# A change to a kernel

A Trainium2 kernel in raw Bass. Each change is traced through the code before it is run; then its result is given, and at the end why.

## The inputs

From the reference program:

~~~python
D_MODEL = 1024
BATCH = 1
SEQ = 512
DEPTH = 2
N_MIXERS = 2
N_MLA = (DEPTH + 1) // 2
N_HGRN = DEPTH // 2
MLA_HEADS = 8
MLA_Q_LORA = 512
MLA_KV_LORA = 256
MLA_NOPE = 128
MLA_ROPE = 64
MLA_V = 128
ROPE_BASE = 10000.0
ATTN_BLOCK = 128
HGRN_HEADS = 8
HGRN_DK = D_MODEL // HGRN_HEADS
HGRN_DV = D_MODEL // HGRN_HEADS
HGRN_CHUNK = 32
D_FF = 4 * D_MODEL
EPS = 1e-6
DEPTH_2 = 1
HEAD_DIM = 64
DSA_HEADS = 16
DSA_KV_DIM = 64
IDX_HEADS = 8
IDX_DIM = 32
DSA_TOPK = 256
NSA_HEADS = 16
NSA_KV_HEADS = 2
NSA_GROUP = NSA_HEADS // NSA_KV_HEADS
CMP_BLOCK = 32
CMP_STRIDE = 16
SEL_BLOCK = 64
SEL_TOPN = 4
WINDOW = 512
SSD_INNER = 2 * D_MODEL
SSD_HEAD_DIM = 64
SSD_HEADS = SSD_INNER // SSD_HEAD_DIM
SSD_GROUPS = 4
SSD_HPG = SSD_HEADS // SSD_GROUPS
SSD_STATE = 128
SSD_CONV_DIM = SSD_INNER + 2 * SSD_GROUPS * SSD_STATE
CONV_WIDTH = 4
SSD_CHUNK = 128
D_FF_2 = 4 * D_MODEL
Q_BLOCK = 128
NEG = -1e30
D_IN = sum(IN_SPLITS)
_drawn_inputs = setup_inputs
def setup_inputs(seed=0):
    out = dict(first_inputs(seed))
    for name, value in second_inputs(seed + 1).items():
        if name != "x":
            out[name + "_2"] = value
    return out
def setup_inputs(seed=0):
    import zlib
    import numpy as np
    out = dict(_drawn_inputs(seed))
    spreads = {}
    factors = {'hgrn_lb_logits': 8.0,
     'norm1_g_2': 6.174,
     'dsa_q_norm_2': 8.0,
     'dsa_k_norm_2': 8.0,
     'nsa_q_norm_2': 8.0,
     'nsa_k_norm_2': 8.0,
     'nsa_cmp_pos_2': 8.0,
     'ssd_conv_b_2': 8.0,
     'ssd_d_2': 8.0,
     'ssd_norm_g_2': 8.0,
     'norm2_g_2': 4.874}
    for name, (base, spread) in spreads.items():
        noise = np.random.default_rng([zlib.crc32(name.encode()), seed]).standard_normal(out[name].shape)
        drawn = base * np.exp(spread * noise) if base else spread * noise
        out[name] = jnp.asarray(drawn.astype(out[name].dtype))
    for name, factor in factors.items():
        out[name] = (out[name] * factor).astype(out[name].dtype)
    return out
~~~

## The kernel

This version passes the check below. Parts that the changes do not touch are left out, as marked.

~~~python
from contextlib import ExitStack
import numpy as np
import concourse.bass as bass
from concourse import mybir
P = 128
F32 = mybir.dt.float32
F32R = mybir.dt.float32r
I32 = mybir.dt.int32
ALU = mybir.AluOpType
ACT = mybir.ActivationFunctionType
AX_X = mybir.AxisListType.X
T = 512
D = 1024
NT = D // P
QT = T // P
# ... lines 16 to 23 left out
CH = 32
N_CH = T // CH
NCMP = 31
SEL_N = 8
# ... lines 28 to 131 left out
        self.sq = sb("sq", 2, T)
        self.ssum = sb("ssum", T)
        self.root = sb("root", 96)
        self.inv = sb("inv", 96)
# ... lines 136 to 161 left out
        self.ps = ctx.enter_context(nc.psum_tensor("ps", [P, 8 * T], F32))
    def sem(self, name):
        if name not in self.sem_of:
            self.sem_of[name] = self.new_sem(name)
        return self.sem_of[name]
# ... lines 167 to 171 left out
    def bank(self, b, rows=slice(0, P)):
        return self.ps[rows, b * T:(b + 1) * T]
    def t(self, name, n, rows=slice(0, P), at=0):
        return self.tab[rows, TABS[name] + at:TABS[name] + at + n]
    def c(self, name, k=0, rows=slice(0, P)):
        return self.col[rows, COLS[name] + k:COLS[name] + k + 1]
# ... lines 178 to 216 left out
def round_block(act, M, b, i=None, step=0, fresh=False):
# ... lines 218 to 222 left out
    act.activation(hi, M.ring[:, b % RING, :], ACT.Copy).then_inc(M.sem("blocks_rounded"), 1)
def rest_block(dve, M, b, i=None, step=0):
# ... lines 225 to 227 left out
def wait_split(pe, M, b, i=None, step=0):
# ... lines 229 to 232 left out
def wait_block(pe, M, b, i=None, step=0):
    need = 16 * (b // RING + 1)
    pe.wait_ge(M.sem(f"weights_in{b % RING}"), need if i is None else i * (16 * step // RING) + need)
def gemm_pe(pe, M, name, tiles, per_tile, rhs, unroll, banks=4, looped=True, first_wait=None):
# ... lines 237 to 260 left out
        mm = split_matmul(pe, M, M.bank(u), b, k, y_hi[:, k, :], y_lo[:, k, :], k == 0, k == NT - 1)
# ... lines 262 to 268 left out
def gemm_split_pe(pe, M, name, tiles, per_tile, hi, lo, unroll, banks=4, first_wait=None, looped=True, base=0,
                  done=0, between={}):
    used, free = M.sem("blocks_used"), M.sem(f"{name}_free")
    def tile(i, u, wait=None):
# ... lines 273 to 293 left out
def gemm_out(eng, M, name, tiles, per_tile, unroll, banks, move, looped=True, given=False, ahead=None):
# ... lines 295 to 316 left out
def norm_act_root(act, M, name, dim):
    act.wait_ge(M.sem("norm_total"), 1 + M.past(name, "total"))
    act.activation(M.root[:, 0:QT], M.norm_bank(name)[:, 0:QT], ACT.Sqrt, bias=M.eps, scale=1.0 / dim)\
       .then_inc(M.sem("norm_root"), 1)
def norm_total_pe(pe, M, bank, src, first=True, last=True):
    for c in range(QT):
        mm = pe.matmul(bank[:, c:c + 1], src[:, c * P:(c + 1) * P], M.t("ones", 1),
                       start=(first and c == 0), stop=last, skip_group_check=True)
    return mm
def norm_spread_pe(pe, M, bank, columns):
    for c in range(QT):
        mm = pe.matmul(bank[:, c * P:(c + 1) * P], columns(c), M.t("ident", P), start=True, stop=True)
    return mm
# ... lines 330 to 332 left out
def norm_pe(pe, M, name, n):
    pe.wait_ge(M.sem("norm_summed"), n + M.past(name, "summed"))
    norm_total_pe(pe, M, M.norm_bank(name), M.ssum).then_inc(M.sem("norm_total"), 1)
# ... lines 336 to 340 left out
def norm_dve_root(dve, M, name):
    dve.wait_ge(M.sem("norm_root"), 1 + M.past(name, "root"))
    dve.reciprocal(M.inv[:, 0:QT], M.root[:, 0:QT]).then_inc(M.sem("norm_inverse"), 1)
    dve.wait_ge(M.sem("norm_spread"), 1 + M.past(name, "spread"))
# ... lines 345 to 371 left out
def att_exp_act(act, M, A, V, n, base):
    act.wait_ge(M.sem(f"{A}_masked"), base + (n + 1))
    for i in range(QT):
        s = V.p[n % 2][:, CAUSAL_AT[i]:CAUSAL_AT[i] + S_LEN[i]]
        e = act.activation(s, s, ACT.Exp, bias=V.ntop[:, n % 2, i:i + 1], scale=1.0,
                           accum_out=V.sum[:, n % 2, i:i + 1])
    e.then_inc(M.sem(f"{A}_exp"), 1)
def att_divide_dve(dve, M, A, V, n, base, gate=None):
# ... lines 380 to 402 left out
def att_out_pe(pe, M, A, V, n, base, values, bank, rows=slice(0, P)):
    pe.wait_ge(M.sem(f"{A}_kept"), base + (n + 1))
    for k in range(QT):
        mm = pe.matmul(M.ps[rows, bank * T + k * P:(bank + 1) * T], values(k),
                       V.pt[:, PT_AT[k]:PT_AT[k] + PT_LEN[k]], start=(k == 0), stop=(k == QT - 1))
# ... lines 408 to 412 left out
        self.top, self.ntop, self.sum, self.inv = [
            rest[:, 1408 + 8 * n:1416 + 8 * n].rearrange("p (a b) -> p a b", b=QT) for n in range(4)]
# ... lines 415 to 418 left out
def to_m_act(act, M, name, per_tile, unroll, banks, ahead=None):
    squared, summed = M.sem("norm_squared"), M.sem("norm_summed")
    def move(t, u):
        act.wait_ge(summed, t + (1 + M.past(name, "summed")))
        act.activation(M.sq[:, u % 2, :], M.bank(u % banks), ACT.Square).then_inc(squared, 1)
        return act.activation(tile_at(M.m, t), M.bank(u % banks), ACT.Copy)
    gemm_out(act, M, name, NT, per_tile, unroll, banks, move, looped=False, ahead=ahead)
    norm_act_root(act, M, name, D)
def to_m_dve(dve, M, name, ahead=None):
# ... lines 428 to 448 left out
        self.scale = b[:, 23, :]
# ... lines 450 to 456 left out
def rope_angles_dve(dve, M, R, waves):
# ... lines 458 to 477 left out
    if waves == 1:
        dve.nop().then_inc(M.sem("small_ready"), 1)
# ... lines 480 to 501 left out
    for rows, out in dst:
# ... lines 503 to 518 left out
def mla_pe(pe, M, R):
    def total(name, n):
        pe.wait_ge(M.sem("norm_summed"), n + M.past(name, "summed"))
        norm_total_pe(pe, M, M.norm_bank(name), M.ssum).then_inc(M.sem("norm_total"), 1)
# ... lines 523 to 543 left out
    part = lambda u, ks: part_of_tile_pe(pe, M, "mla_o", u, M.a_hi, M.a_lo, ks)
# ... lines 545 to 591 left out
    norm_total_pe(pe, M, M.norm_bank("mla_o"), M.ssum).then_inc(M.sem("norm_total"), 1)
# ... lines 593 to 595 left out
def mla_act(act, M, R):
# ... lines 597 to 602 left out
    round_block(act, M, 0, fresh=True)
    for k in range(1, NT):
        high(k)
    round_block(act, M, 1, fresh=True)
    for k in range(NT):
        if k >= 2:
            act.wait_ge(M.sem("norm_summed"), k - 1 + M.past("norm_0", "summed"))
        act.activation(M.sq[:, k % 2, :], M.h[:, k, :], ACT.Square).then_inc(M.sem("norm_squared"), 1)
# ... lines 611 to 616 left out
    def square(name, n, first, dim):
        for k in range(n):
# ... lines 619 to 621 left out
            act.activation(M.sq[:, k % 2, :], R.proj[:, first + k, :], ACT.Square).then_inc(M.sem("norm_squared"), 1)
# ... lines 623 to 644 left out
    for h in range(MLA_H):
# ... lines 646 to 653 left out
        act.activation(M.a_hi[:, h, :], M.bank(6), ACT.Copy).then_inc(M.sem("mla_y_high"), 1)
    to_m_act(act, M, "mla_o", 1, 4, 4, round_ahead(act, M))
MLA_O_AT = {4: (0,), 5: (1,), 6: (2, 3)}
def mla_dve(dve, M, R):
# ... lines 658 to 674 left out
    dve.wait_ge(M.sem("norm_root"), 1 + M.past("norm_0", "root"))
    dve.reciprocal(M.inv[:, 0:QT], M.root[:, 0:QT]).then_inc(M.sem("norm_inverse"), 1)
    rest(5)
    dve.wait_ge(M.sem("norm_spread"), 1 + M.past("norm_0", "spread"))
    dve.tensor_copy(R.scale, M.norm_bank("norm_0"))
    dve.drain()
    def project(t):
        dve.wait_ge(M.sem("blocks_used"), t + 1)
        dve.tensor_tensor(R.proj[:, t, :], M.bank(MLA_IN_BANK[t]), R.scale, ALU.mult)\
           .then_inc(M.sem("mla_in_free"), 1)
    def total(name, k):
        deferred_sum_dve(dve, M, name, k)
    def scale(name, first, n):
# ... lines 688 to 746 left out
def deferred_tile_act(act, M, norm, k, gain):
    act.activation(M.a_hi[:, k, :], M.h[:, k, :], ACT.Copy, scale=gain(k)).then_inc(M.sem("tile_rounded"), 1)
    if k >= 2:
        act.wait_ge(M.sem("norm_summed"), k - 1 + M.past(norm, "summed"))
    act.activation(M.sq[:, k % 2, :], M.h[:, k, :], ACT.Square).then_inc(M.sem("norm_squared"), 1)
# ... lines 752 to 774 left out
def norm_total_once_pe(pe, M, norm):
    pe.wait_ge(M.sem("norm_summed"), NT + M.past(norm, "summed"))
    norm_total_pe(pe, M, M.norm_bank(norm), M.ssum).then_inc(M.sem("norm_total"), 1)
def split_norm_dve(dve, M, name, src, gain, hi, lo, before=None):
    def scale(k):
# ... lines 780 to 792 left out
def split_norm_act(act, M, name, hi):
    for k in range(SPLIT_NORMS[name]):
        act.wait_ge(M.sem("tile_scaled"), k + 1 + scaled_before(name))
        act.activation(hi(k), M.sq[:, k % 2, :], ACT.Copy).then_inc(M.sem("tile_rounded"), 1)
    act.wait_ge(M.sem("norm_scaled"), SPLIT_NORMS[name] + M.past(name, "scaled"))
def split_input_dve(dve, M, name, gain, lo, before=None):
# ... lines 799 to 817 left out
def mlp_pe(pe, M, name, norm, a_lo):
    total = lambda: norm_total_once_pe(pe, M, norm)
    spread = lambda: norm_root_pe(pe, M, norm)
    for part in range(2):
# ... lines 822 to 826 left out
        elif part == 0:
            gemm_split_pe(pe, M, f"{name}_up0", HALF, 1, hi, lo, 4, first_wait=wait_scaled(pe, M, norm),
                          between={1: total, 2: spread})
# ... lines 830 to 838 left out
def half_total_pe(pe, M, bank, src, half, first=True, last=True):
    for c in (2 * half, 2 * half + 1):
        mm = pe.matmul(M.bank(bank)[:, c:c + 1], src[:, c * P:(c + 1) * P], M.t("ones", 1),
                       start=(first and c == 2 * half), stop=last, skip_group_check=True)
# ... lines 843 to 845 left out
        mm = pe.matmul(M.bank(bank)[:, c * P:(c + 1) * P], M.inv[:, c:c + 1].broadcast_to([P, P]), M.t("ident", P),
                       start=True, stop=True)
# ... lines 848 to 852 left out
def half_inverse_dve(dve, M, name, half):
    c = slice(2 * half, 2 * half + 2)
    dve.wait_ge(M.sem("norm_root"), half + 1 + M.past(name, "root"))
    dve.reciprocal(M.inv[:, c], M.root[:, c]).then_inc(M.sem("norm_inverse"), 1)
def down_tail_pe(pe, M, name):
# ... lines 858 to 867 left out
    def total(half):
        pe.wait_ge(M.sem("norm_summed"), NT + half + M.past(branch, "summed"))
        half_total_pe(pe, M, BRANCH_BANK[half], M.ssum, half).then_inc(M.sem("norm_total"), 1)
    def spread(half):
        pe.wait_ge(M.sem("norm_inverse"), half + 1 + M.past(branch, "inverse"))
        half_spread_pe(pe, M, BRANCH_BANK[half], half).then_inc(M.sem("norm_spread"), 1)
    pe.wait_ge(M.sem(f"{down}_free"), NT - 1)
    for blk in range(2):
        block(NT - 2, blk, DOWN, slice(0, T)).then_inc(used, 1)
# ... lines 877 to 888 left out
def input_halves_pe(pe, M, norm, name, n, a_lo, free=None):
    def total(half, k):
        pe.wait_ge(M.sem("norm_squared"), NT * half + k + 1 + M.past(norm, "squared"))
        half_total_pe(pe, M, INPUT_BANK[half], M.sq[:, k % 2, :], half, k == 0, k == NT - 1)\
            .then_inc(M.sem("norm_summed"), 1)
    def spread(half):
        pe.wait_ge(M.sem("norm_inverse"), half + 1 + M.past(norm, "inverse"))
        half_spread_pe(pe, M, INPUT_BANK[half], half).then_inc(M.sem("norm_spread"), 1)
# ... lines 897 to 921 left out
def input_halves_act(act, M, norm, branch):
    def square(half, k):
        act.wait_ge(M.sem("norm_added"), NT * half + k + 1 + M.past(branch, "added"))
# ... lines 925 to 928 left out
    def root(half):
# ... lines 930 to 949 left out
def down_halves_dve(dve, M, name, gain_m, norm, gain, lo, kept=None, filler=None):
# ... lines 951 to 964 left out
    def added(half, ks):
        cols = TOKENS[half]
        dve.wait_ge(M.sem("norm_spread"), half + 1 + M.past(branch, "spread"))
# ... lines 968 to 973 left out
    def scale(half, k):
# ... lines 975 to 978 left out
    def divided(half):
        cols = TOKENS[half]
        dve.wait_ge(M.sem("norm_spread"), half + 1 + M.past(norm, "spread"))
# ... lines 982 to 1004 left out
    added(1, range(4, NT))
# ... lines 1006 to 1013 left out
def hidden_act(act, M, name, part, root=None):
    used, free, ahead = M.sem("blocks_used"), M.sem(f"{name}_up{part}_free"), round_ahead(act, M)
# ... lines 1016 to 1021 left out
    for u in range(4):
        tile(None, u)
        if root and u == 1:
            norm_act_root(act, M, root, D)
# ... lines 1026 to 1028 left out
def hidden_dve(dve, M, name, part, norm, root=False):
# ... lines 1030 to 1038 left out
    if part == 0:
        dve.drain().then_inc(M.sem(f"{name}_hidden"), 2)
        rest_block(dve, M, first + RING)
        dve.wait_ge(M.sem("norm_root"), 1 + M.past(norm, "root"))
        dve.reciprocal(M.inv[:, 0:QT], M.root[:, 0:QT]).then_inc(M.sem("norm_inverse"), 1)
        rest_block(dve, M, first + 1 + RING)
        dve.wait_ge(M.sem("norm_spread"), 1 + M.past(norm, "spread"))
# ... lines 1046 to 1060 left out
def mlp_input_act(act, M, name, norm, branch, gain):
    act.drain().then_inc(M.sem(f"{name}_up0_free"), 4)
    for k in range(NT):
        act.wait_ge(M.sem("norm_added"), k + 1 + M.past(branch, "added"))
        deferred_tile_act(act, M, norm, k, gain)
def mlp_act(act, M, name, norm, branch, gain):
# ... lines 1067 to 1071 left out
    gemm_out(act, M, f"{name}_down0", NT, 2, 2, 2,
             lambda t, u: act.activation(tile_at(M.m, t), M.bank(DOWN + u % 2), ACT.Copy), given=True,
             ahead=round_ahead(act, M))
    hidden_act(act, M, name, 1)
    def square(i, u):
        act.wait_ge(M.sem(f"{down}_free"), u + 3 if i is None else i * 2 + (u + 3))
        act.activation(M.sq[:, u % 2, :], tile_at(M.m, u if i is None else i * 2 + u), ACT.Square)\
# ... lines 1079 to 1088 left out
    def half_square(half):
        act.wait_ge(M.sem(f"{down}_free"), NT + 2 + half)
        act.activation(M.sq[:, 1, TOKENS[half]], M.m[:, NT - 1, TOKENS[half]], ACT.Square)\
           .then_inc(M.sem("norm_squared"), 1)
    def half_root(half):
        act.wait_ge(M.sem("norm_total"), half + 1 + M.past(f"{name}_down", "total"))
# ... lines 1095 to 1103 left out
def mlp_dve(dve, M, name, norm):
# ... lines 1105 to 1121 left out
    with dve.Fori(0, NT // 2 - 1) as i:
        for u in range(2):
            for blk in range(2):
                rest_block(dve, M, FIRST[down] + 2 * u + blk + RING, i, 4)
            add(i, u)
# ... lines 1127 to 1132 stand in the diff
        (self.sq, self.f, self.sg, self.v, self.k, self.logf, self.b, self.d_ref, self.d_last,
         self.e_ref, self.e_b, self.masked, self.q_rel, self.k_rel, self.q_dec, self.gate) = \
            [b[:, n, :] for n in range(16)]
        self.e_neg = self.d_ref
# ... lines 1137 to 1143 stand in the diff
        self.tmp = small(2, 5).rearrange("p (n c) -> p n c", c=8)
def hgrn_bounds_act(act, M, R):
    act.wait_ge(M.sem("small_ready"), 2)
    act.activation(R.tmp[:, 1:3, :], R.tmp[:, 1:3, :], ACT.Exp).then_inc(M.sem("small_done"), 1)
def hgrn_bounds_dve(dve, M, R):
# ... lines 1149 to 1161 left out
    dve.tensor_tensor(t[1], t[1], t[4], ALU.mult)
    dve.tensor_tensor(t[2], t[2], t[4], ALU.mult)
    dve.drain()
    dve.tensor_tensor(t[2], t[2], t[1], ALU.add)
    dve.drain()
# ... lines 1167 to 1186 stand in the diff
        pe.wait_ge(M.sem("hg_vt"), i + (ahead + 1))
        for t in range(QT):
# ... lines 1189 to 1229 stand in the diff
        pe.wait_ge(M.sem("hg_v"), i + 1)
        if not nxt:
# ... lines 1232 to 1276 stand in the diff
    gemm_split_pe(pe, M, "hgrn_o", NT, 1, lambda k: R.y_hi[:, k, :], lambda k: R.y_lo[:, k, :], 4, done=4)
    idle_pe(pe, M, 4, 3)
    pe.wait_ge(M.sem("norm_summed"), NT + 2 + M.past("hgrn_o", "summed"))
    norm_total_pe(pe, M, M.norm_bank("hgrn_o"), M.ssum).then_inc(M.sem("norm_total"), 1)
    idle_pe(pe, M, 4, 2)
    norm_root_pe(pe, M, "hgrn_o")
    idle_pe(pe, M, 4, 6)
def hgrn_act(act, M, R):
    hgrn_bounds_act(act, M, R)
    def keep_values(i, ahead):
        act.wait_ge(M.sem("blocks_used"), i * 4 + (FIRST["hgrn_heads"] + 4 * ahead + 3))
        act.activation(R.vt, M.bank(2), ACT.Copy).then_inc(M.sem("hg_vt"), 1)
    def values(i, ahead):
        act.wait_ge(M.sem("hg_v_turned"), i + (ahead + 1))
        act.activation(R.v, M.bank(2), ACT.Copy).then_inc(M.sem("hg_v"), 1)
# ... lines 1292 to 1294 left out
    def front(i, ahead):
# ... lines 1296 to 1307 left out
        act.wait_ge(M.sem("hg_diffs"), i + (ahead + 1))
        act.activation(R.e_ref, R.d_ref, ACT.Exp).then_inc(M.sem("hg_exp"), 1)
        act.activation(R.e_neg, R.d_ref, ACT.Exp, scale=-1.0).then_inc(M.sem("hg_exp"), 1)
        act.activation(R.e_last, R.d_last, ACT.Exp).then_inc(M.sem("hg_exp"), 1)
# ... lines 1312 to 1321 stand in the diff
            keep_values(i, 1)
# ... lines 1323 to 1334 stand in the diff
    with act.Fori(0, 7) as i:
        body(i, True)
    body(7, False)
    to_m_act(act, M, "hgrn_o", 1, 4, 4, round_ahead(act, M))
def hgrn_dve(dve, M, R):
    hgrn_bounds_dve(dve, M, R)
    chunks = lambda x: x.rearrange("p (c t) -> p c t", t=CH)
    mask = M.t("chunks", P).bitcast(I32).unsqueeze(1).broadcast_to([P, QT, P])
# ... lines 1343 to 1347 left out
    def front(i, ahead):
# ... lines 1349 to 1361 left out
        dve.tensor_tensor(chunks(R.d_ref), b, b[:, :, 16:17].broadcast_to([P, N_CH, CH]), ALU.subtract)
        dve.tensor_tensor(chunks(R.d_last), b[:, :, 31:32].broadcast_to([P, N_CH, CH]), b, ALU.subtract)
        dve.drain().then_inc(M.sem("hg_diffs"), 1)
        dve.wait_ge(M.sem("hg_exp"), i * 4 + (4 * ahead + 2))
        dve.tensor_tensor(R.q_rel, R.sq, R.e_ref, ALU.mult)
        dve.tensor_tensor(R.k_rel, R.k, R.e_neg, ALU.mult)
        dve.drain().then_inc(M.sem("hg_rel"), 1)
        dve.wait_ge(M.sem("hg_exp"), i * 4 + (4 * ahead + 4))
        dve.tensor_tensor(R.k_dec, R.k, R.e_last, ALU.mult)
# ... lines 1371 to 1373 left out
        rest_next(i, ahead, 3)
    def front_rest():
        dve.tensor_tensor(R.q_dec, R.sq, R.e_b, ALU.mult)
        dve.tensor_tensor(R.gate, R.sg, M.bank(3), ALU.mult)
        dve.drain().then_inc(M.sem("hg_gate_free"), 1)
    def body(i, nxt):
# ... lines 1380 to 1400 stand in the diff
            rest_next(i, 1, 2)
# ... lines 1402 to 1412 stand in the diff
            front_rest()
    dve.wait_ge(M.sem("blocks_split"), splits_before(FIRST["hgrn_heads"] + 4))
    rest_next(0, 0, 0)
    front(0, 0)
# ... lines 1417 to 1423 left out
LOWER, UPPER = slice(0, 64), slice(64, P)
HALVES = (LOWER, UPPER)
# ... lines 1426 to 1429 left out
        mm = pe.matmul(M.bank(7)[:, 8 * k + 2 * c:8 * k + 2 * c + 2], M.sq[:, k % 2, c * P:(c + 1) * P],
                       M.t("halves", P)[:, 0:P:64], start=True, stop=True)
    mm.then_inc(M.sem("norm_summed"), 1)
def head_spread_pe(pe, M, k):
    for c in range(QT):
        for half in range(2):
            mm = pe.matmul(M.bank(6 + k % 2, HALVES[half])[:, c * P:(c + 1) * P],
                           M.inv[:, 8 * k + 2 * c + half:8 * k + 2 * c + half + 1].broadcast_to([P, 64]),
                           M.t("ident", P), start=True, stop=True)
# ... lines 1439 to 1447 left out
def head_norms_act(act, M, name, srcs):
    for k, src in enumerate(srcs):
        if k >= 2:
            act.wait_ge(M.sem("norm_summed"), k - 1 + M.past(name, "summed"))
        act.activation(M.sq[:, k % 2, :], src, ACT.Square).then_inc(M.sem("norm_squared"), 1)
    n = len(srcs)
    act.wait_ge(M.sem("norm_summed"), n + M.past(name, "summed"))
    act.activation(M.root[:, 0:8 * n], M.bank(7)[:, 0:8 * n], ACT.Sqrt, bias=M.eps, scale=1.0 / 64)\
       .then_inc(M.sem("norm_root"), 1)
def head_norms_dve(dve, M, name, srcs, gains):
    n = len(srcs)
    dve.wait_ge(M.sem("norm_root"), 1 + M.past(name, "root"))
    dve.reciprocal(M.inv[:, 0:8 * n], M.root[:, 0:8 * n]).then_inc(M.sem("norm_inverse"), 1)
    for k, (src, gain) in enumerate(zip(srcs, gains)):
        dve.wait_ge(M.sem("norm_spread"), k + 1 + M.past(name, "spread"))
# ... lines 1463 to 1465 left out
class PairView:
    def __init__(self, p, pt, small):
        self.p, self.pt = p, pt
        self.top, self.ntop, self.sum, self.inv = [small[:, 16 * n:16 * n + 16].rearrange("p (a b) -> p a b", b=QT)
                                                   for n in range(4)]
PAIR_S_AT = [[896, 1024, 512, 0], [2432, 1280, 2048, 1536]]
# ... lines 1472 to 1477 left out
class Pairs:
    def __init__(self, M, name, unroll, q, view, staged, kinds, y, before, more=None):
# ... lines 1480 to 1485 left out
        self.before = before
# ... lines 1487 to 1494 left out
    def stage_pool(self, pool, M, normed, first, n, more_ready=None):
        A, per, each = self.name, len(self.items), len(self.kinds)
        def stage(i, u, again):
            if again:
                pool.wait_ge(M.sem(f"{A}_scores"), i * per + ((u + 1) * each - per))
                pool.nop()
# ... lines 1501 to 1504 left out
            if self.more is not None and again:
                pool.wait_ge(M.sem(f"{A}_out"), i * per + ((u + 1) * each - per))
                pool.nop()
# ... lines 1508 to 1521 left out
    def pe(self, pe, M, extra=None):
        A, V, per = self.name, self.view, len(self.items)
        def scores(i, n):
# ... lines 1525 to 1529 left out
            for half, t in PAIR_ORDER:
                rows, at = HALVES[half], PAIR_S_AT[half][t]
                if (half, t) == PAIR_ORDER[-1]:
                    pe.wait_ge(M.sem("pair_shared_bank"), i * per + (n + 1 + self.before))
                mm = pe.matmul(M.ps[:, at:at + S_LEN[t]], self.staged[rows, u, t * P:(t + 1) * P],
# ... lines 1535 to 1550 left out
        def out(i, n):
            u, kind = self.item(n)
            pair = i * self.unroll + (n // per * self.unroll + u)
            pe.wait_ge(M.sem(f"{A}_kept"), i * (6 * per) + 6 * (n + 1))
            first, last = kind == 0, kind == len(self.kinds) - 1
            if first and not (isinstance(i, int) and pair == 0):
                pe.wait_ge(M.sem(f"{A}_y"), pair)
            if extra and first:
                pe.wait_ge(M.sem(f"{A}_more_staged"), pair + 1)
                extra(u, PAIR_OUT)
                first = False
            values = self.kinds[kind][1]
            for k in (0, 1, 3, 2):
                piece, at = PIECE_AT[k]
                for half in range(2):
                    mm = pe.matmul(M.ps[HALVES[half], PAIR_OUT * T + k * P:(PAIR_OUT + 1) * T],
                                   values[:, k * P + 64 * half:k * P + 64 * half + 64],
                                   V.pt[n % 2][half][piece][:, at:at + PT_LEN[k]],
                                   start=(first and k == 0), stop=(last and k == 2), skip_group_check=True)
            mm.then_inc(M.sem(f"{A}_out"), 1)
# ... lines 1571 to 1583 left out
    def act(self, act, M):
# ... lines 1585 to 1598 left out
        def finish(i, n):
            u, kind = self.item(n)
            if kind == len(self.kinds) - 1:
                act.wait_ge(M.sem(f"{A}_out"), i * per + (n + 1))
                act.activation(tile_at(self.y, i * self.unroll + (n // per * self.unroll + u)), M.bank(PAIR_OUT),
                               ACT.Copy).then_inc(M.sem(f"{A}_y"), 1)
# ... lines 1605 to 1620 left out
    def dve(self, dve, M, gate=None):
# ... lines 1622 to 1733 left out
def dsa_pe(pe, M, R):
    used, free = M.sem("blocks_used"), M.sem("dsa_in_free")
    def project(t):
        pe.wait_ge(free, t + 1)
        b = FIRST["dsa_in"] + t
        wait_split(pe, M, b)
        for k in range(BLK):
            mm = split_matmul(pe, M, M.bank(t % 2), b, k, M.a_hi[:, k, :], M.a2_lo[:, k, :], k == 0, k == 7)
        mm.then_inc(used, 1)
# ... lines 1743 to 1759 left out
    def spread(k):
        if k == 0:
            pe.wait_ge(M.sem("norm_inverse"), 1 + M.past("dsa_norm", "inverse"))
        if k >= 2:
            pe.wait_ge(M.sem("norm_scaled"), k - 1 + M.past("dsa_norm", "scaled"))
        head_spread_pe(pe, M, k)
# ... lines 1766 to 1776 left out
def dsa_act(act, M, R):
    def out(t):
        act.wait_ge(M.sem("blocks_used"), FIRST["dsa_in"] + t + 1)
        bank, given = M.bank(t % 2), M.sem("dsa_in_free")
        if t == 0:
            for rows in HALVES:
                act.activation(R.key[rows, :], bank[LOWER, :], ACT.Copy)
                act.activation(R.value_t[rows, :], bank[UPPER, :], ACT.Copy)
            act.drain().then_inc(given, 1)
        elif t < 3:
            act.activation(R.iq[:, t - 1, :], bank, ACT.Copy).then_inc(given, 1)
        elif t == 3:
            act.activation(R.narrow, bank, ACT.Copy)
            for j in range(4):
                act.activation(R.ikz[32 * j:32 * j + 32, j, :], bank[0:32, :], ACT.Copy)
            act.drain().then_inc(M.sem("small_kept"), 1)
            act.nop().then_inc(given, 1)
        elif t < 12:
            act.activation(R.q[:, t - 4, :], bank, ACT.Copy).then_inc(given, 1)
        else:
            act.activation(M.m[:, t - 12, :], bank, ACT.Sigmoid).then_inc(given, 1)
        round_block(act, M, FIRST["dsa_in"] + t + 2)
# ... lines 1799 to 1814 left out
    def square(k, src):
# ... lines 1816 to 1818 left out
        act.activation(M.sq[:, k % 2, :], src, ACT.Square).then_inc(M.sem("norm_squared"), 1)
# ... lines 1820 to 1833 left out
def dsa_dve(dve, M, R):
# ... lines 1835 to 1857 left out
    def scaled(k):
        src, gain = (R.q[:, k - 1, :], M.c("dsa_q")) if k else (R.key, M.c("dsa_k"))
        dve.wait_ge(M.sem("norm_spread"), k + 1 + M.past("dsa_norm", "spread"))
# ... lines 1861 to 1863 left out
    dve.wait_ge(M.sem("norm_root"), 1 + M.past("dsa_norm", "root"))
    dve.reciprocal(M.inv[:, 0:72], M.root[:, 0:72]).then_inc(M.sem("norm_inverse"), 1)
# ... lines 1866 to 1874 left out
def dsa_pool(pool, M, R):
    rows = M.residual.rearrange("(k p) t -> p k t", p=P)
    for n in range(4):
        tiles, cols = slice(4 * (n % 2), 4 * (n % 2) + 4), TOKENS[n // 2]
        pool.wait_ge(M.sem("norm_added"), 4 * n + 4 + M.past("mlp1_down", "added"))
        pool.dma_start(rows[:, tiles, cols], M.h[:, tiles, cols]).then_inc(M.sem(f"residual_out{n}"), 16)
# ... lines 1881 to 1925 left out
        self.part, at = M.carve(at, P)
# ... lines 1927 to 1940 left out
def nsa_pe(pe, M, R):
# ... lines 1942 to 1971 left out
    def spread(k):
        if k == 0:
            pe.wait_ge(M.sem("norm_inverse"), 1 + M.past("nsa_norm", "inverse"))
        if k >= 2:
            pe.wait_ge(M.sem("norm_scaled"), k - 1 + M.past("nsa_norm", "scaled"))
        head_spread_pe(pe, M, k)
    total = lambda k: head_total_pe(pe, M, "nsa_norm", k)
# ... lines 1979 to 2046 left out
        mm = split_matmul(pe, M, M.bank(STEP_BANK), b, k, M.a_hi[:, k, :], M.a2_lo[:, k, :], k == 0, k == 7)
    mm.then_inc(used, 1)
    branch_of_pairs_pe(pe, M, "nsa", NT)
def nsa_act(act, M, R, ssd):
    def out(t, u):
        return act.activation(R.proj[t], M.bank(u % 4), ACT.Copy)
# ... lines 2053 to 2057 left out
    def square(k):
# ... lines 2059 to 2061 left out
        act.activation(M.sq[:, k % 2, :], srcs[k], ACT.Square).then_inc(M.sem("norm_squared"), 1)
# ... lines 2063 to 2085 left out
    for c in range(4):
        rows = slice(32 * c, 32 * c + 32)
# ... lines 2088 to 2096 left out
    def keep(n):
        act.wait_ge(M.sem("nsa_cmp_turned"), n + 1)
        act.activation(R.pt[:, QUARTERS[n], :], M.bank(4 + n), ACT.Copy).then_inc(M.sem("nsa_cmp_kept"), 1)
# ... lines 2100 to 2117 left out
def nsa_dve(dve, M, R, dsa, ssd):
# ... lines 2119 to 2156 left out
    def scaled(k):
        dve.wait_ge(M.sem("norm_spread"), k + 1 + M.past("nsa_norm", "spread"))
# ... lines 2159 to 2162 left out
    dve.wait_ge(M.sem("norm_root"), 1 + M.past("nsa_norm", "root"))
    dve.reciprocal(M.inv[:, 0:88], M.root[:, 0:88]).then_inc(M.sem("norm_inverse"), 1)
# ... lines 2165 to 2203 left out
        part = R.part.rearrange("p (i n) -> p i n", n=32)
# ... lines 2205 to 2224 left out
    bias = M.t("sel_bias", 32).rearrange("p (i j) -> p i j", j=SEL_N)
# ... lines 2226 to 2236 left out
    dve.tensor_tensor(R.eq, R.eq, M.t("before", 64).unsqueeze(1).broadcast_to([P, 8, 64]), ALU.mult)
# ... lines 2238 to 2254 left out
    def gate(i, u, half, kind):
# ... lines 2256 to 2269 left out
        mm = norm_total_pe(pe, M, M.norm_bank(name), M.sq[:, k % 2, :], first=(k == 0), last=(k == NT - 1))
# ... lines 2271 to 2274 left out
def input_norm_act(act, M, name, after, fill=None):
    for k in range(NT):
        if after:
            act.wait_ge(M.sem("norm_added"), k + 1 + M.past(after, "added"))
        if k >= 2:
            act.wait_ge(M.sem("norm_summed"), k - 1 + M.past(name, "summed"))
        act.activation(M.sq[:, k % 2, :], M.h[:, k, :], ACT.Square).then_inc(M.sem("norm_squared"), 1)
# ... lines 2282 to 2297 left out
        self.gate = [take(4), take(4)]
# ... lines 2299 to 2302 left out
        self.state = [None] + take(3)
# ... lines 2304 to 2308 left out
        self.rows = M.ssd_rows
# ... lines 2310 to 2327 left out
def ssd_pe(pe, M, R):
    used = M.sem("blocks_used")
    ones_row = lambda k: M.t("ident", 1, at=k).broadcast_to([P, P])
    def project(g, s):
        n = STEPS * g + s
        if n >= 2 and (n - 2) % STEPS >= 6:
            pe.wait_ge(M.sem("ssd_gate"), gate_tiles(n - 1))
        else:
            pe.wait_ge(M.sem("ssd_free"), 2 + conv_tiles(max(n - 1, 0)))
        b = FIRST["ssd_in"] + n
        wait_split(pe, M, b)
        for k in range(BLK):
            mm = split_matmul(pe, M, M.bank(n % 2), b, k, M.a_hi[:, k, :], M.a2_lo[:, k, :], k == 0, k == 7)
        mm.then_inc(used, 1)
    def gate(s):
# ... lines 2343 to 2369 left out
    def states(g):
        pe.wait_ge(M.sem("ssd_b_kept"), g + 1)
        for c in range(N_STATE):
            pe.wait_ge(M.sem("ssd_xw"), N_STATE * g + c + 1)
            pe.matmul(M.bank(3 + c), R.b_tok[:, c * P:(c + 1) * P], R.xw[c], start=True, stop=True)\
              .then_inc(M.sem("ssd_added"), 1)
# ... lines 2376 to 2391 left out
        bank = 6 if pair % 2 == 0 else 3
# ... lines 2393 to 2438 left out
def ssd_out_pe(pe, M, R):
    pe.wait_ge(M.sem("ssd_free"), SSD_READ + NT)
    idle_pe(pe, M, 0, 4)
    for t in range(NT):
        pe.wait_ge(M.sem("ssd_out_free"), t + 1)
        for blk in range(2):
            b = FIRST["ssd_out"] + 2 * t + blk
            wait_split(pe, M, b)
            for k in range(BLK):
                kk = BLK * blk + k
                if t == 0:
                    if kk == 6:
                        pe.wait_ge(M.sem("norm_summed"), 16 + M.past("ssd_norm", "summed"))
                        norm_total_pe(pe, M, M.norm_bank("ssd_norm"), M.ssum).then_inc(M.sem("norm_total"), 1)
# ... lines 2453 to 2457 left out
def ssd_act(act, M, R):
    def project(g, s):
        n = STEPS * g + s
        round_block(act, M, FIRST["ssd_in"] + n + 2)
        if s < 6:
            act.wait_ge(M.sem("ssd_conv"), 6 * g + s + 1)
            x = R.conv[g % 2][s]
            act.activation(x, x, ACT.Silu).then_inc(M.sem("ssd_x"), 1)
        else:
            act.wait_ge(M.sem("blocks_used"), FIRST["ssd_in"] + n + 1)
            act.activation(R.gate[g % 2][s - 6], M.bank(n % 2), ACT.Silu).then_inc(M.sem("ssd_gate"), 1)
# ... lines 2469 to 2479 left out
    def gate(s):
# ... lines 2481 to 2544 left out
    act.activation(ab, ab, ACT.Exp, scale=-1.0).then_inc(M.sem("small_done"), 1)
# ... lines 2546 to 2560 left out
        dve.tensor_copy(R.rows[:, :], M.t("ident", P))
# ... lines 2562 to 2589 left out
def ssd_dve(dve, M, R):
    dve.drain().then_inc(M.sem("ssd_free"), 2)
    def project(g, s):
        n = STEPS * g + s
        if s < 6:
            dve.wait_ge(M.sem("blocks_used"), FIRST["ssd_in"] + n + 1)
            tile = 4 * g + s if s < 4 else (16 + g if s == 4 else 20 + g)
            w = [M.c("conv_w", 24 * k + tile) for k in range(4)]
            out, src = R.conv[g % 2][s], M.bank(n % 2)
            dve.tensor_scalar(out, src, w[3], M.c("conv_b", tile), ALU.mult, ALU.add)
            dve.drain()
            for back in (1, 2, 3):
                dve.scalar_tensor_tensor(out=out[:, back:T], in0=src[:, 0:T - back], scalar=w[3 - back],
                                         in1=out[:, back:T], op0=ALU.mult, op1=ALU.add)
                dve.drain()
            dve.nop().then_inc(M.sem("ssd_conv"), 1)
            dve.nop().then_inc(M.sem("ssd_free"), 1)
            rest_block(dve, M, FIRST["ssd_in"] + n + 2)
        else:
            rest_block(dve, M, FIRST["ssd_in"] + n + 2)
# ... lines 2610 to 2612 left out
    def states(g):
        for c in range(N_STATE):
            dve.wait_ge(M.sem("ssd_added"), N_STATE * g + c + 1)
            if c == 0:
                dve.tensor_copy(R.state[1], M.bank(3))
            else:
                dve.tensor_tensor(heads(R.state[c + 1]), heads(R.state[c]), by_head(R.chunk_decay, c, g), ALU.mult)
                dve.drain()
                dve.tensor_tensor(R.state[c + 1], R.state[c + 1], M.bank(3 + c), ALU.add)
            dve.drain().then_inc(M.sem("ssd_state"), 1)
# ... lines 2623 to 2714 left out
def ssd_out_dve(dve, M, R, low):
# ... lines 2716 to 2721 left out
    def scale(t):
# ... lines 2723 to 2763 left out
def to_h_dve(dve, M, name, per_tile, unroll, banks, looped=True, ahead=None, base=0, given=False):
# ... lines 2765 to 2767 left out
    gemm_out(dve, M, name, NT, per_tile, unroll, banks, move, looped=looped, ahead=ahead, given=given)
# ... lines 2769 to 2799 left out
    ahead = round_ahead(act, M)
# ... lines 2801 to 2837 left out
        M = Memory(nc, ctx)
        M.residual = residual
        M.eps = EPS
# ... lines 2841 to 2923 left out
        for part in range(2):
# ... lines 2925 to 2980 left out
def lay_columns(v):
# ... lines 2982 to 2985 left out
    rows = lambda x: np.asarray(x).reshape(-1, P).T
# ... lines 2987 to 3009 left out
def kernel(**inputs):
# ... lines 3011 to 3025 left out
    residual = nc.dram_tensor("residual", (D, T), F32, kind="Internal").ap()
# ... lines 3027 to 3029 left out
~~~

## The check

Each version is built for the chip and then run in the instruction-level simulator with its race detector on. The run must end, and the outputs must be finite and agree with the reference within bounds. A version can fail by a data race, a semaphore race, a deadlock, NaN or inf, wrong values, a read of memory that it has not written, or a refusal by the build. The simulator fills memory that was never written with NaN and refuses most reads of bytes that still belong to an earlier tile.

## Change 1, to the kernel above

~~~diff
--- before.py
+++ after.py
@@ -1127,6 +1127,8 @@
     add(None, NT - 2)
     for n in range(2):
         rest_block(dve, M, (FIRST[down] + 2 * NT if name == "mlp0" else FIRST["dsa_in"]) + n)
+PAIR_BANK, KEY_BANK, OUT_T_BANK, OUT_BANK = 4, 5, 6, 7
+STATE_BANK = (PAIR_BANK, KEY_BANK, OUT_T_BANK, OUT_BANK)
 class Hgrn:
     def __init__(self, M):
         b = M.big
@@ -1137,7 +1139,7 @@
         self.e_last = self.k_dec = self.d_last
         self.vt, self.norm = M.pair[:, 0, :], M.pair[:, 1, :]
         self.y_lo, self.y_hi = M.hid_lo[:, 0:8, :], M.hid_lo[:, 8:16, :]
-        self.kz = M.m[:, 0:4, :]
+        self.kt, self.ot = M.m[:, 0, :], M.m[:, 1, :]
         self.state = M.m[:, 4:8, :].rearrange("p a b -> p (a b)").rearrange("p (c d) -> p c d", d=P)
         small = lambda n, k=1: M.extra[:, 3, 8 * n:8 * (n + k)]
         self.lb, self.one_lb = small(0), small(1)
@@ -1167,20 +1169,17 @@
     dve.tensor_tensor(R.lb, t[2], t[1], ALU.subtract)
     dve.drain()
     dve.tensor_scalar(R.one_lb, R.lb, -1.0, 1.0, ALU.mult, ALU.add)
-    dve.memset(R.kz, 0.0)
     dve.memset(R.masked, 0.0)
     dve.drain()
 def hgrn_pe(pe, M, R):
     used = M.sem("blocks_used")
     readers = ["hg_banks_free", "hg_banks_free", "hg_v", "hg_gate_free"]
-    def project(j, i, ahead, between=None):
+    def project(j, i, ahead):
         b = FIRST["hgrn_heads"] + 4 * ahead + j
         pe.wait_ge(M.sem("blocks_split"), i * 4 + (splits_before(b) + 1))
         if ahead:
             pe.wait_ge(M.sem(readers[j]), i + 1)
         for k in range(BLK):
-            if k == (4 if j else 6) and between:
-                between()
             mm = split_matmul(pe, M, M.bank(j), b, k, M.a_hi[:, k, :], M.a_lo[:, k, :], k == 0, k == 7)
         mm.then_inc(used, 1)
     def turn_values(i, ahead):
@@ -1189,41 +1188,56 @@
             s = slice(t * P, (t + 1) * P)
             mm = pe.transpose(M.bank(2)[:, s], R.vt[:, s], M.t("ident", P))
         mm.then_inc(M.sem("hg_v_turned"), 1)
-    def states(tt, bank):
-        for r in range(4):
-            mm = pe.matmul(M.bank(bank)[:, r * P:(r + 1) * P], R.kz[:, r, tt * P:(tt + 1) * P],
-                           R.v[:, tt * P:(tt + 1) * P], start=True, stop=True)
+    def states():
+        for t in range(QT):
+            for r in range(4):
+                if 4 * t + r < N_CH - 1:
+                    rows, s = slice(CH * r, CH * r + CH), slice(t * P, (t + 1) * P)
+                    mm = pe.matmul(M.bank(STATE_BANK[r])[:, s], R.kt[rows, s], R.v[rows, s], start=True, stop=True)
         mm.then_inc(M.sem("hg_chunk_states"), 1)
-    def total(i):
-        pe.wait_ge(M.sem("hg_squared"), i + 1)
-        norm_total_pe(pe, M, M.bank(7), M.sq[:, 0, :]).then_inc(M.sem("hg_total"), 1)
-    def spread(i):
-        pe.wait_ge(M.sem("hg_inverse"), i + 1)
-        norm_spread_pe(pe, M, M.bank(7), lambda c: M.inv[:, c:c + 1].broadcast_to([P, P]))\
-            .then_inc(M.sem("hg_spread"), 1)
+    def turn_out(i):
+        pe.wait_ge(M.sem("hg_scaled"), i + 1)
+        for t in range(QT):
+            s = slice(t * P, (t + 1) * P)
+            mm = pe.transpose(M.bank(OUT_T_BANK)[:, s], R.ot[:, s], M.t("ident", P))
+        mm.then_inc(M.sem("hg_out_turned"), 1)
+    def out(i):
+        pe.wait_ge(M.sem("hg_pairs_masked"), i + 1)
+        pe.wait_ge(M.sem("hg_chained"), i * 4 + 3)
+        for t in range(QT):
+            s = slice(t * P, (t + 1) * P)
+            pe.matmul(M.bank(OUT_BANK)[:, s], R.masked[:, s], R.v[:, s], start=(t == 0), stop=False,
+                      skip_group_check=True)
+        for c in range(1, N_CH):
+            t, r = c // 4, c % 4
+            if c == N_CH - 4:
+                pe.wait_ge(M.sem("hg_chained"), i * 4 + 4)
+            mm = pe.matmul(M.bank(OUT_BANK, slice(CH * r, CH * r + CH))[:, t * P:(t + 1) * P],
+                           R.q_dec[:, c * CH:(c + 1) * CH], R.state[:, c, :], start=False, stop=(c >= N_CH - 4),
+                           skip_group_check=True)
+        mm.then_inc(M.sem("hg_out"), 1)
     part = lambda u, ks: part_of_tile_pe(pe, M, "hgrn_o", u, R.y_hi, R.y_lo, ks)
     def head(i, nxt, prev):
         if nxt:
-            project(0, i, 1, (lambda: total(i - 1)) if prev else None)
-            project(1, i, 1, (lambda: spread(i - 1)) if prev else None)
+            project(0, i, 1)
+            project(1, i, 1)
+            if prev:
+                turn_out(i - 1)
         elif prev:
             pe.wait_ge(M.sem("hg_banks_free"), 8)
             pe.wait_ge(M.sem("hg_y_split"), 6)
             part(0, range(0, 6))
-            total(i - 1)
-            spread(i - 1)
             part(1, range(0, 4))
+            turn_out(i - 1)
         pe.wait_ge(M.sem("hg_rel"), i + 1)
-        if prev:
-            pe.wait_ge(M.sem("hg_y"), i)
         for t in range(QT):
             s = slice(t * P, (t + 1) * P)
-            mm = pe.matmul(M.bank(4)[:, s], R.k_rel[:, s], R.q_rel[:, s], start=True, stop=True)
+            mm = pe.matmul(M.bank(PAIR_BANK)[:, s], R.k_rel[:, s], R.q_rel[:, s], start=True, stop=True)
         mm.then_inc(M.sem("hg_pairs"), 1)
         pe.wait_ge(M.sem("hg_dec"), i + 1)
         for t in range(QT):
             s = slice(t * P, (t + 1) * P)
-            mm = pe.transpose(M.bank(5)[:, s], R.k_dec[:, s], M.t("ident", P))
+            mm = pe.transpose(M.bank(KEY_BANK)[:, s], R.k_dec[:, s], M.t("ident", P))
         mm.then_inc(M.sem("hg_keys_turned"), 1)
         if nxt:
             project(2, i, 1)
@@ -1232,45 +1246,28 @@
             part(1, range(4, 6))
             part(2, range(0, 3))
         pe.wait_ge(M.sem("hg_keys_kept"), i + 1)
-        states(0, 6)
-        states(1, 5)
-        if not nxt:
-            part(2, range(3, 6))
-        def last_states():
-            pe.wait_ge(M.sem("hg_chained"), i * 4 + 1)
-            states(2, 6)
-            pe.wait_ge(M.sem("hg_chained"), i * 4 + 2)
-            states(3, 5)
+        pe.wait_ge(M.sem("hg_pairs_masked"), i + 1)
+        if prev:
+            pe.wait_ge(M.sem("hg_y"), i)
+        states()
         if nxt:
-            project(3, i, 1, last_states)
+            project(3, i, 1)
             turn_values(i, 1)
         else:
-            last_states()
+            part(2, range(3, 6))
             pe.wait_ge(M.sem("hg_y_split"), 7)
             for u in range(3):
                 part(u, range(6, 7))
-        pe.wait_ge(M.sem("hg_chained"), i * 4 + 4)
-        pe.wait_ge(M.sem("hg_pairs_masked"), i + 1)
-        for t in range(QT):
-            s = slice(t * P, (t + 1) * P)
-            pe.matmul(M.bank(4)[:, s], R.v[:, s], R.masked[:, s], start=(t == 0), stop=False,
-                      skip_group_check=True)
-            for r in range(4):
-                c = 4 * t + r
-                w = slice(c * CH, (c + 1) * CH)
-                mm = pe.matmul(M.bank(4)[:, w], R.state[:, c, :], R.q_dec[:, w], start=False, stop=(c == N_CH - 1),
-                               skip_group_check=True)
-        mm.then_inc(M.sem("hg_out"), 1)
+        out(i)
     input_halves_pe(pe, M, "norm_2", "hgrn_heads", 4, M.a_lo)
     turn_values(0, 0)
     head(0, True, False)
     with pe.Fori(1, MLA_H - 1) as i:
         head(i, True, True)
     head(7, False, True)
-    total(7)
-    spread(7)
     pe.wait_ge(M.sem("hg_gate_free"), 8)
     part(3, range(0, 7))
+    turn_out(7)
     pe.wait_ge(M.sem("hg_y_split"), 8)
     for u in range(4):
         part(u, range(7, 8))
@@ -1312,10 +1309,7 @@
         act.activation(R.e_b, R.b, ACT.Exp).then_inc(M.sem("hg_exp"), 1)
     def body(i, nxt):
         act.wait_ge(M.sem("hg_keys_turned"), i + 1)
-        for r in range(4):
-            rows = slice(32 * r, 32 * r + 32)
-            act.activation(R.kz[rows, r, :], M.bank(5, rows), ACT.Copy)
-        act.drain().then_inc(M.sem("hg_keys_kept"), 1)
+        act.activation(R.kt, M.bank(KEY_BANK), ACT.Copy).then_inc(M.sem("hg_keys_kept"), 1)
         if nxt:
             round_next(i, 1, 0)
             round_next(i, 1, 1)
@@ -1323,12 +1317,19 @@
             round_next(i, 1, 2)
             front(i, 1)
         act.wait_ge(M.sem("hg_out"), i + 1)
-        act.activation(M.sq[:, 0, :], M.bank(4), ACT.Square).then_inc(M.sem("hg_squared"), 1)
+        for t in range(QT):
+            s = slice(t * P, (t + 1) * P)
+            act.activation(M.sq[:, 0, s], M.bank(OUT_BANK)[:, s], ACT.Square, accum_out=M.root[:, QT + t:QT + t + 1])
+        act.drain()
+        act.activation(M.root[:, 0:QT], M.root[:, QT:2 * QT], ACT.Sqrt, bias=M.eps, scale=1.0 / P)\
+           .then_inc(M.sem("hg_root"), 1)
         if nxt:
             values(i, 1)
-        act.wait_ge(M.sem("hg_total"), i + 1)
-        act.activation(M.root[:, 0:QT], M.bank(7)[:, 0:QT], ACT.Sqrt, bias=M.eps, scale=1.0 / P)\
-           .then_inc(M.sem("hg_root"), 1)
+        act.wait_ge(M.sem("hg_inverse"), i + 1)
+        for t in range(QT):
+            s = slice(t * P, (t + 1) * P)
+            act.activation(R.ot[:, s], M.bank(OUT_BANK)[:, s], ACT.Copy, scale=M.inv[:, t:t + 1])
+        act.drain().then_inc(M.sem("hg_scaled"), 1)
     round_next(0, 0, 0)
     keep_values(0, 0)
     front(0, 0)
@@ -1380,21 +1381,23 @@
         dve.wait_ge(M.sem("hg_pairs"), i + 1)
         dve.memset(R.state[:, 0, :], 0.0)
         dve.copy_predicated(R.masked.rearrange("p (a b) -> p a b", a=QT), mask,
-                            M.bank(4).rearrange("p (a b) -> p a b", a=QT))
+                            M.bank(PAIR_BANK).rearrange("p (a b) -> p a b", a=QT))
         dve.drain().then_inc(M.sem("hg_pairs_masked"), 1)
         if nxt:
             rest_next(i, 1, 0)
         for t in range(QT):
             if nxt and t == 2:
                 rest_next(i, 1, 1)
-            dve.wait_ge(M.sem("hg_chunk_states"), i * 4 + (t + 1))
+            if t == 0:
+                dve.wait_ge(M.sem("hg_chunk_states"), i + 1)
             for r in range(4):
                 c = 4 * t + r
                 if c == N_CH - 1:
                     continue
+                added = M.bank(STATE_BANK[r])[:, t * P:(t + 1) * P]
                 dve.scalar_tensor_tensor(out=R.state[:, c + 1, :], in0=R.state[:, c, :],
                                          scalar=R.e_b[:, c * CH + 31:c * CH + 32],
-                                         in1=M.bank(6 - t % 2)[:, r * P:(r + 1) * P], op0=ALU.mult, op1=ALU.add)
+                                         in1=added, op0=ALU.mult, op1=ALU.add)
                 dve.drain()
             dve.nop().then_inc(M.sem("hg_chained"), 1)
         if nxt:
@@ -1402,11 +1405,9 @@
             front(i, 1)
         dve.wait_ge(M.sem("hg_root"), i + 1)
         dve.reciprocal(M.inv[:, 0:QT], M.root[:, 0:QT]).then_inc(M.sem("hg_inverse"), 1)
-        dve.wait_ge(M.sem("hg_spread"), i + 1)
-        dve.scalar_tensor_tensor(out=R.norm, in0=R.gate, scalar=M.c("o_norm"), in1=M.bank(7),
-                                 op0=ALU.mult, op1=ALU.mult)
-        dve.drain()
-        dve.tensor_tensor(R.norm, R.norm, M.bank(4), ALU.mult).then_inc(M.sem("hg_y"), 1)
+        dve.wait_ge(M.sem("hg_out_turned"), i + 1)
+        dve.scalar_tensor_tensor(out=R.norm, in0=R.gate, scalar=M.c("o_norm"), in1=M.bank(OUT_T_BANK),
+                                 op0=ALU.mult, op1=ALU.mult).then_inc(M.sem("hg_y"), 1)
         dve.drain()
         split_dve(dve, R.norm, tile_at(R.y_hi, i), tile_at(R.y_lo, i)).then_inc(M.sem("hg_y_split"), 1)
         if nxt:
~~~

### Trace

1. Hunks in order.
 - Constants: `STATE_BANK` = banks 4, 5, 6, 7. These banks also serve as pair, key, turned-output and output bank.
 - `Hgrn`: `kz` (m tiles 0 to 3) becomes `kt` (m tile 0) and `ot` (m tile 1). The `kz` memset goes.
 - `hgrn_pe`: `project` loses `between`. `states` uses 32-row operands and increments `hg_chunk_states` once per head. `total` and `spread` go, `turn_out` and `out` come, and `head` is reordered.
 - `hgrn_act`: one key copy; squares with `accum_out` into root columns 4 to 7; Sqrt; scaled copy into `ot`, `hg_scaled`.
 - `hgrn_dve`: the chain reads `STATE_BANK[r]`. The final product reads bank 6.

2. Is the algebra preserved? Pairs are `k_rel.T @ q_rel`, so `masked` is [key, query]. With `R.masked[:, s]` stationary and `R.v[:, s]` moving, the result is [query, dv]. The state term takes `R.q_dec[:, c*CH:(c+1)*CH]` [dk, 32 queries] against `R.state[:, c, :]` [dk, dv], giving 32 query rows at partition 32r, columns of tile t. The layouts match. Chunk 0 is skipped; its state is the memset zero, so nothing is lost.

3. Chunk states: `kt` is `k_dec` turned, [token, dk]. `R.kt[rows, s]` against `R.v[rows, s]` gives [dk, dv] from 32 tokens, as the zero-padded `kz` did. c = 0 goes to bank 4 columns 0 to 127, c = 7 to bank 7 columns 128 to 255, and c = 14 to bank 6 columns 384 to 511. c = 15 is skipped on both sides. The DVE reads `M.bank(STATE_BANK[r])[:, t * P:(t + 1) * P]`, the same places.

4. Are operand positions legal? Row starts are 0, 32, 64, 96 with K = 32. Output starts in `out` are 0, 32, 64, 96 with M = 32. The Trainium skill's TensorE page allows both sets of tile positions. Its PSUM page warns that different row tiles must not write one bank together; here row tile r writes only bank 4 + r. In `out`, all matmuls contract over 128 rows, and column tiles of one bank touch disjoint partitions.

5. Accumulation in bank 7. The first masked matmul, `start=(t == 0)`, clears the bits of all four quadrants and writes columns 0 to 127. t = 1 to 3 find clear bits and overwrite, which also disposes of the old chunk states in that bank. Each state matmul then finds set bits and adds. No later start clears them, and matmuls write in issue order. `stop` at c = 12 to 15 falls once in each quadrant.

6. Does `out` overwrite bank 7 while the chain reads it? Bank 7 holds c = 3, 7, 11, read in t = 0, 1, 2. The third `hg_chained` increment follows a drain, and PE waits `i * 4 + 3`. The remaining reads, c = 12, 13, 14, are in banks 4, 5, 6. States 1 to 12 exist by then; c = 12 needs state 12, made at c = 11. The wait for `i * 4 + 4` covers states 13 to 15. For i = 0 these are 3 and 4, for i = 7 they are 31 and 32, and the DVE gives four per head.

7. Does `states` hit live banks? Bank 4: `hg_pairs_masked >= i + 1`. Bank 5: `hg_keys_kept >= i + 1`. Bank 6: `hg_y >= i` when `prev`. Bank 7: the ACT reads it for the squares and for `ot`, and PE passed `hg_scaled >= i` in `turn_out(i - 1)` earlier in the same head. All four are covered. At head 0, any earlier ACT or DVE reading of these banks lies before those engines' own increments.

8. Pairs and keys of head i write banks 4 and 5, which head i - 1's chain read. PE waited `hg_chained` up to 4(i-1)+4 in `out(i - 1)`. `turn_out(i - 1)` writes bank 6 after that same wait.

9. SBUF reuse. `ot` is rewritten after `hg_inverse >= i + 1`, which needs `hg_root` and hence `hg_out(i)`; PE had finished `turn_out(i - 1)` before it. `kt` is rewritten after `hg_keys_turned`, behind the previous `states` on PE. `v` is rewritten by `values` after `hg_out >= i + 1`. `masked` and state 0 are rewritten after the next `hg_pairs`. `q_dec` is rewritten by `front_rest` after `hg_out_turned`, which PE gives later than `out(i)`; `gate`, read by the DVE's own final product, is rewritten there after the drain that follows that product. `e_b` is rewritten by the ACT after `hg_diffs`, given after the chain.

10. Norm statistics. Squares of [token, dv] summed along the free axis give one total per token in columns 4 to 7; root is 96 wide. `act.drain()` stands before the Sqrt that reads them. The ACT pointer `scale=M.inv[:, t:t + 1]` is read after `hg_inverse >= i + 1`; the next reciprocal waits for the next `hg_root`, after those copies. Root 0 to 3 is not rewritten before that reciprocal has read it, by the same `hg_inverse`. Layout and divisor, `scale=1.0 / P`, agree with the old totals.

11. Final product: bank 6 is [dv, token], already scaled; `M.c("o_norm")` is per dv and `R.gate` is [dv, token]. Only one operand is in PSUM. A drain precedes the split.

12. Can it deadlock? Middle trip i = 3 on PE: projects 0 and 1 need `hg_banks_free >= 4`, from the DVE's `front(2, 1)`, which precedes its `hg_root` wait. `turn_out(2)` needs `hg_scaled >= 3`; the ACT first passes `values(2, 1)`, fed by `turn_values(2, 1)` issued before `out(2)`, then `hg_inverse`, which needs no PE step beyond `out(2)`. The DVE then gets `hg_out_turned`, gives `hg_y = 3` and runs `front_rest`, so `hg_gate_free` reaches 4 for project 3. `states` needs `hg_y >= 3` and `hg_pairs_masked >= 4`; neither waits on a later PE step. `rest_next(i, 1, 1)` at t = 2 depends on an earlier project. The omitted ring waits are not shown, but projects 0 to 2 still precede `states` and project 3 still precedes `out`.

13. Last trip: head 7 waits `hg_y_split` 6 before `turn_out(6)` and 7 after it. `turn_out(7)` follows `part(3, ...)`, whose `hg_gate_free >= 8` was given in DVE body 6. `hg_y_split >= 8` then follows. `to_m_act` overwrites m tile 1 for an output tile whose last part PE issues after `turn_out(7)`; the gemm wait itself is in omitted lines.

14. Removed names: `hg_squared`, `hg_total` and `hg_spread` lose both increment and wait. `hg_chunk_states` is counted one per head on both sides. No printed line still reads `kz`.

15. No fault emerges. The riskiest access is `out` writing bank 7 while the chain is still in tile 3, closed by `pe.wait_ge(M.sem("hg_chained"), i * 4 + 3)` with c = 15 skipped. The residual risk is a builder rule on 32-row tiles at partition 96. The forecast is a pass.

Verdict before the run: it passes the check (chance of passing: 86 in 100).

### Result

The version passed the check. It also gave the right result on a Trainium2 chip.

## Why change 1 passed

A near version failed with a data race:

~~~text
PsumBankConflict: PSUM bank conflict (core 0): DVE READ(ps) and the earlier PE WRITE(ps) both use PSUM bank 4, partitions 0-31, and nothing orders them: the earlier instruction is PE instruction #2647 and engine DVE is only synchronized with PE instructions through #2638.
Prior Instruction I-2997 :  PE Matmult out=[dt.float32@ps_set+2432:[[4096, 128], [1, 128]]] in=[dt.float32@big_50_set+1920:[[16384, 32], [1, 128]], dt.float32@m_set+384:[[4096, 32], [1, 128]]] start_tensor_calc=True stop_tensor_calc=True tile_size=(32, 128) tile_position=(0, 0) 
[cut]
~~~

From that version to this one:

~~~diff
--- before.py
+++ after.py
@@ -1195,5 +1195,5 @@
                     rows, s = slice(CH * r, CH * r + CH), slice(t * P, (t + 1) * P)
                     mm = pe.matmul(M.bank(STATE_BANK[r])[:, s], R.kt[rows, s], R.v[rows, s], start=True, stop=True)
-            mm.then_inc(M.sem("hg_chunk_states"), 1)
+        mm.then_inc(M.sem("hg_chunk_states"), 1)
     def turn_out(i):
         pe.wait_ge(M.sem("hg_scaled"), i + 1)
@@ -1380,5 +1380,5 @@
     def body(i, nxt):
         dve.wait_ge(M.sem("hg_pairs"), i + 1)
-        dve.nop()
+        dve.memset(R.state[:, 0, :], 0.0)
         dve.copy_predicated(R.masked.rearrange("p (a b) -> p a b", a=QT), mask,
                             M.bank(PAIR_BANK).rearrange("p (a b) -> p a b", a=QT))
@@ -1389,5 +1389,6 @@
             if nxt and t == 2:
                 rest_next(i, 1, 1)
-            dve.wait_ge(M.sem("hg_chunk_states"), i * 4 + (t + 1))
+            if t == 0:
+                dve.wait_ge(M.sem("hg_chunk_states"), i + 1)
             for r in range(4):
                 c = 4 * t + r
@@ -1395,10 +1396,7 @@
                     continue
                 added = M.bank(STATE_BANK[r])[:, t * P:(t + 1) * P]
-                if c == 0:
-                    dve.tensor_copy(R.state[:, 1, :], added)
-                else:
-                    dve.scalar_tensor_tensor(out=R.state[:, c + 1, :], in0=R.state[:, c, :],
-                                             scalar=R.e_b[:, c * CH + 31:c * CH + 32],
-                                             in1=added, op0=ALU.mult, op1=ALU.add)
+                dve.scalar_tensor_tensor(out=R.state[:, c + 1, :], in0=R.state[:, c, :],
+                                         scalar=R.e_b[:, c * CH + 31:c * CH + 32],
+                                         in1=added, op0=ALU.mult, op1=ALU.add)
                 dve.drain()
             dve.nop().then_inc(M.sem("hg_chained"), 1)
~~~

The easiest place to break is the DVE chain reading banks 4 to 7 while PE is still filling them. `STATE_BANK[r]` gives each bank one chunk per tile: bank 4 holds c = 0, 4, 8, 12. So a chunk that is finished shares its bank with chunks still to be written. What keeps it right is the single increment after the `t` loop of `states`, `mm.then_inc(M.sem("hg_chunk_states"), 1)`, with the one DVE wait, `dve.wait_ge(M.sem("hg_chunk_states"), i + 1)`. No chain read starts before all 15 matmuls.

The near version incremented after each tile and waited for `i * 4 + (t + 1)`. Its message names a PE write at ps+2432 with `m_set+384`. 2432 - 4*512 = 384, so this is t = 3, r = 0, c = 12 in bank 4. DVE was ordered only through #2638, nine before #2647. With one instruction per matmul, that is the last of tile 0. The DVE read is therefore likely the copy of c = 0, in columns 0 to 127 of bank 4. The columns are disjoint, but the Trainium skill's PSUM page guards by bank and quadrant, not address, and the message agrees.

`out` writes only bank 7, and its `hg_chained` wait for `i * 4 + 3` puts that after the chain's reads there. Its wait for `i * 4 + 4` covers states 13 to 15, and puts the chain's last reads of banks 4 to 6 before the next head rewrites those banks.

The trace in hindsight. The forecast was right. The reasons are incomplete, though. Steps 1 and 14 noted one `hg_chunk_states` per head, step 3 matched the places and step 6 closed the chain against `out`. No step asked whether the chain could read a bank while `states` still wrote another chunk into it, which is the fault the near version shows. Step 15 named a different access as riskiest.

Step 12 rested partly on left-out lines: where `hg_banks_free` and the first `hg_gate_free` are given. Step 13 left the gemm wait open, and step 7 did not print the head 0 readers. The pass settles these for this run, along with step 15's doubt about 32-row tiles at partition 96; the chip run gave the right result too.

To carry over. When a change spreads one producer's tiles over shared PSUM banks, check that the consumer's first read waits for the last write into that bank and quadrant, not just for the write of its own columns, or that the later writes there wait for the consumer's reads.
